# A change to a kernel

A Trainium2 kernel in Tile. Each change is traced through the code before it is run; then its result is given, and at the end why.

## The inputs

From the reference program:

~~~python
D_MODEL = 1024
BATCH = 1
SEQ = 1024
DEPTH = 1
GDN_HEADS = 4
GDN_HEAD_DIM = 128
GDN_WIDTH = GDN_HEADS * GDN_HEAD_DIM
GDN_CONV = 4
GDN_CHUNK = 64
DIL_HEADS = 8
DIL_HEAD_DIM = 64
DIL_WIDTH = DIL_HEADS * DIL_HEAD_DIM
DIL_PATTERNS = ((128, 1), (512, 4), (2048, 16))
BAND_BLOCK = 128
MIX_WIDTH = GDN_WIDTH + DIL_WIDTH
IN_COLS = 3 * GDN_WIDTH + GDN_WIDTH + 2 * GDN_HEADS + 3 * DIL_WIDTH
D_FF = 2816
FFN_CONV = 3
EPS = 1e-6
kernel_name = "hymba_gdn_dilated_convffn"
_drawn_inputs = setup_inputs
def setup_inputs(seed: int = 0) -> dict:
    key = jax.random.key(seed)
    ks = jax.random.split(key, 14)
    f32 = jnp.float32
    x = jax.random.normal(ks[0], (BATCH, SEQ, D_MODEL), f32)
    norm1_w = 1.0 + 0.02 * jax.random.normal(ks[1], (DEPTH, D_MODEL), f32)
    w_in = jax.random.normal(ks[2], (DEPTH, D_MODEL, IN_COLS), f32) * D_MODEL ** -0.5
    conv_qkv_w = jax.random.normal(ks[3], (DEPTH, GDN_CONV, 3 * GDN_WIDTH), f32) * GDN_CONV ** -0.5
    a_log = jnp.log(jax.random.uniform(ks[4], (DEPTH, GDN_HEADS), f32, 1.0, 16.0))
    dt = jnp.exp(jax.random.uniform(ks[5], (DEPTH, GDN_HEADS), f32, math.log(1e-3), math.log(1e-1)))
    dt_bias = dt + jnp.log(-jnp.expm1(-dt))
    gdn_norm_w = 1.0 + 0.02 * jax.random.normal(ks[6], (DEPTH, GDN_HEAD_DIM), f32)
    w_out = jax.random.normal(ks[7], (DEPTH, MIX_WIDTH, D_MODEL), f32) * MIX_WIDTH ** -0.5
    norm2_w = 1.0 + 0.02 * jax.random.normal(ks[8], (DEPTH, D_MODEL), f32)
    w_up = jax.random.normal(ks[9], (DEPTH, D_MODEL, 2 * D_FF), f32) * D_MODEL ** -0.5
    ffn_conv_w = jax.random.normal(ks[10], (DEPTH, FFN_CONV, 2 * D_FF), f32) * FFN_CONV ** -0.5
    w_down = jax.random.normal(ks[11], (DEPTH, D_FF, D_MODEL), f32) * D_FF ** -0.5
    final_norm_w = 1.0 + 0.02 * jax.random.normal(ks[12], (D_MODEL,), f32)
    return {"x": x, "norm1_w": norm1_w, "w_in": w_in, "conv_qkv_w": conv_qkv_w,
            "a_log": a_log, "dt_bias": dt_bias, "gdn_norm_w": gdn_norm_w, "w_out": w_out,
            "norm2_w": norm2_w, "w_up": w_up, "ffn_conv_w": ffn_conv_w, "w_down": w_down,
            "final_norm_w": final_norm_w}
def setup_inputs(seed=0):
    import zlib
    import numpy as np
    out = dict(_drawn_inputs(seed))
    spreads = {}
    factors = {'norm1_w': 3.633, 'gdn_norm_w': 6.476, 'norm2_w': 12.03, 'final_norm_w': 8.342}
    for name, (base, spread) in spreads.items():
        noise = np.random.default_rng([zlib.crc32(name.encode()), seed]).standard_normal(out[name].shape)
        drawn = base * np.exp(spread * noise) if base else spread * noise
        out[name] = __import__('jax').numpy.asarray(drawn.astype(out[name].dtype))
    for name, factor in factors.items():
        out[name] = (out[name] * factor).astype(out[name].dtype)
    return out
~~~

## The kernel

This version passes the check below. Parts that the changes do not touch are left out, as marked.

~~~python
import numpy as np
from contextlib import ExitStack
import concourse.bass as bass
import concourse.tile as tile
from concourse import mybir
F32 = mybir.dt.float32
F32R = mybir.dt.float32r
AF = mybir.ActivationFunctionType
OP = mybir.AluOpType
AX = mybir.AxisListType
PSUM = bass.MemoryType.PSUM
DRAM = bass.MemoryType.DRAM
P = 128
S = 1024
KT = 8
H = 4
NCH = 8
FT = 22
DOWN_GROUP = 2
NEG = -1.0e30
EPS = 1e-6
SLOTS = {"kT": 2, "kU": 2, "dv": 2, "dw": 2, "kt": 4, "uy": 5, "qa": 4, "ev": 2, "go": 2, "Xa": 7, "Xb": 9}
TURNS = {"kT*": ("kT", "kU"), "dv*": ("dv", "dw"), "X": ("Xa",) * 7 + ("Xb",) * 9}
HTAGS = ("kU", "kU", "dw", "dw", "kt", "kt", "kt", "kt", "uy", "uy", "uy", "uy", "uy", "qa", "qa", "qa", "qa",
         "ev", "ev", "go", "go") + ("Xa",) * 7
ATAGS = ("kU", "kU", "dw", "dw", "kt", "kt", "kt", "kt", "uy", "uy", "uy", "uy", "uy", "qa", "qa", "qa", "qa", "go",
         "go") + ("Xa",) * 7
# ... lines 28 to 35 stand in the diff
        self.free = {}
        self.ready = {}
        self.made = {}
        self.used = {}
        self.rings = {}
        self.streams = []
        self.done = set()
    def add(self, level, gen):
        self.streams.append([self.pe, level, len(self.streams), gen])
    def slot(self, tile, tag, bufs):
        ring = self.rings.setdefault(tag, [])
        name = tile.tensor.name
        self.ready[name] = self.used.get(ring[-bufs], 0.0) if len(ring) >= bufs else 0.0
        ring.append(name)
# ... lines 50 to 68 left out
    def need(self, *tiles, slack=0.0):
        return max([0.0] + [self.ready.get(t.tensor.name, 0.0) for t in tiles]) - self.pe + slack
    def until(self, name):
        while name not in self.done:
            yield 0.3
# ... lines 74 to 91 left out
    def __init__(self, wv, eng, name, fixed, per, lag=0.28):
        self.args = wv, eng, name, fixed, per, lag
    def __getattr__(self, op):
        wv, eng, name, fixed, per, lag = self.args
# ... lines 96 to 103 left out
def hybrid_layer(tc, I, out):
    nc = tc.nc
    wv = Weave()
    ve = Engine(wv, nc.vector, "vector", 0.07, 0.00105)
    ac = Engine(wv, nc.scalar, "scalar", 0.23, 0.00072)
    po_ = Engine(wv, nc.gpsimd, "gpsimd", 0.1, 0.0019)
    sy = Engine(wv, nc.sync, "sync", 0.05, 0.00142, 2.2)
    es = ExitStack()
    cp = es.enter_context(tc.tile_pool(name="cp", bufs=1))
    wp = es.enter_context(tc.tile_pool(name="wp", bufs=1))
    lp = es.enter_context(tc.tile_pool(name="lp", bufs=1))
    sp = es.enter_context(tc.tile_pool(name="sp", bufs=1))
    pp_ = es.enter_context(tc.tile_pool(name="pp", bufs=2, space=PSUM))
    dp = es.enter_context(tc.tile_pool(name="dp", bufs=1, space=DRAM))
    def tile_(pool, shape, dt, name, tag, bufs):
        return wv.slot(pool.tile(list(shape), dt, name=name, tag=tag, bufs=bufs), tag, bufs)
    turns = {}
    def A(name, tag, dt=F32, shape=(P, 1024)):
        if tag in TURNS:
            i = turns[tag] = turns.get(tag, -1) + 1
            tag = TURNS[tag][i % len(TURNS[tag])]
        return tile_(lp, shape, dt, name, tag, SLOTS[tag])
    def X(name, dt=F32R):
        return A(name, "X", dt)
    def const(name, shape, src=None):
        t = cp.tile(list(shape), F32, name=name)
        if src is not None:
            sy.dma_start(t, src)
        return t
    order = mybir.DependencyInfo(mybir.DependencyClass.NoSync, mybir.DependencyReason.DATA)
    def after(inst, anchor):
        tc.add_manual_dep(inst.ins, anchor.ins.name, order, reason="keeps a slot free until it is needed")
    def mm(dst, lhs, rhs, us, start=True, stop=True, **kw):
        tc.stamp_issue_order_token(nc.tensor.matmul(dst, lhs, rhs, start=start, stop=stop, **kw).ins, TOKEN)
        wv.product(us, dst, lhs, rhs)
    def tp(dst, src):
        tc.stamp_issue_order_token(nc.tensor.transpose(dst, src, ident).ins, TOKEN)
        wv.product(0.11, dst, src)
    def mm3(dst, lhs, rhs, first, last, **kw):
        us = 0.2135 * rhs[0].shape[-1] / 512
        mm(dst, lhs[0], rhs[0], us, first, False, **kw)
        mm(dst, lhs[0], rhs[1], us, False, False, **kw)
        mm(dst, lhs[1], rhs[0], us, False, last, **kw)
    def split(src, hi, lo):
        ac.activation(hi, src, AF.Copy)
        ve.tensor_tensor(lo, src, hi.bitcast(F32), op=OP.subtract)
    def weight(src, n=1024):
        st = tile_(wp, [P, n], F32, "wst", "wst", 2)
        sy.dma_start(st, src)
        hi = tile_(wp, [P, n], F32R, "whi", "whi", 2)
        lo = tile_(wp, [P, n], F32R, "wlo", "wlo", 2)
        split(st, hi, lo)
        return hi, lo
    def wk(src):
        return [t.rearrange("p (k m) -> p k m", k=KT) for t in weight(src)]
    n1 = const("n1", [P, KT], I["n1"])
    ident = const("ident", [P, P], I["ident"])
    mhalf = const("mhalf", [P, NCH])
    ve.memset(mhalf, -0.5)
    phalf = const("phalf", [P, NCH])
    ve.memset(phalf, 0.5)
    def rsqrt(dst, src, n):
        po_.tensor_tensor(dst, src, mhalf[:, :n], op=OP.pow)
    mixer = dp.tile([8, P, S], F32, name="mixer")
    mdram = dp.tile([H, 32, 1024], F32, name="mdram")
    xdram = dp.tile([H, 32, 1024], F32, name="xdram")
    apark = dp.tile([4, 3, P, S], F32, name="apark")
    qpark = dp.tile([H, P, S], F32, name="qpark")
# ... lines 172 to 178 stand in the diff
        while max(wv.need(*tiles), wv.slot_free(tag, 2)) > 0:
            yield max(wv.need(*tiles), wv.slot_free(tag, 2))
        return bank(tag)
    def half(i):
        return slice(i * 512, i * 512 + 512)
    def v8(t):
        return t.rearrange("p (c t) -> p c t", c=NCH)
    xs, xts = [], []
    acc = A("acc", "go")
    wk0 = []
    for k in range(KT):
        if k % 2 == 0:
            wst = tile_(wp, [P, 2, 384], F32, "wst", "wst", 2)
            sy.dma_start(wst, I["w0"][k // 2])
        xt = A("xt", ("kT*", "dv*")[k % 2])
        xts.append(xt)
        sy.dma_start(xt, I["xT"][k * P:(k + 1) * P, :])
        if k % 2 == 0:
            whi, wlo = [A(nm, "uy", F32R, (P, 2, 384)) if k < 4 else A(nm, "kt", F32R, (P, 2, 384))
                        for nm in ("whi", "wlo")]
            split(wst, whi, wlo)
            wk0.append((whi, wlo))
        hi = X("xhi")
        lo = X("xlo")
        ac.activation(hi, xt, AF.Copy, scale=n1[:, k:k + 1])
        ve.scalar_tensor_tensor(lo, xt, n1[:, k:k + 1], hi.bitcast(F32), op0=OP.mult, op1=OP.subtract)
        xs.append((hi, lo))
        sq = A("sq", "qa")
        ac.activation(sq, xt, AF.Square)
        if k == 0:
            sq0 = sq
        elif k == 1:
            po_.tensor_tensor(acc, sq0, sq, op=OP.add)
        else:
            po_.tensor_tensor(acc, acc, sq, op=OP.add)
    ones = const("ones", [P, 8])
    ve.memset(ones, 1.0)
    tri = tile_(sp, [P, P], F32, "tri", "r0", 1)
    sy.dma_start(tri, I["tri"])
# ... lines 218 to 222 left out
    gw2 = const("gw2", [P, 1])
    ve.tensor_scalar(gw2, gnw, 0.5, None, op0=OP.mult)
# ... lines 225 to 241 left out
    def norms():
# ... lines 243 to 248 left out
        for h in range(2):
            pb = yield from next_bank("atr")
# ... lines 251 to 258 left out
    def gates():
# ... lines 260 to 266 left out
        pt = yield from next_bank("atr", barow)
# ... lines 268 to 273 left out
        ve.tensor_scalar(beta, beta, 1.0, None, op0=OP.add)
# ... lines 275 to 279 left out
        ac.activation(az, az, AF.Exp, scale=-1.0)
        ac.activation(az, az, AF.Ln, bias=1.0)
        ve.scalar_tensor_tensor(az, zt, 0.0, az, op0=OP.max, op1=OP.add)
        ea = sp.tile([P, H], F32, name="ea")
        ac.activation(ea, alog, AF.Exp)
        g = sp.tile([P, NCH, H], F32, name="g")
        ve.scalar_tensor_tensor(g, az, -1.0, ea[:, None, :].to_broadcast([P, NCH, H]), op0=OP.mult,
                                       op1=OP.mult)
        pt = yield from next_bank("atr", g)
        mm(pt[:, :NCH * H], tri, g.rearrange("p c h -> p (c h)"), 0.215)
        ve.tensor_copy(gc, pt[:, :NCH * H].rearrange("p (c h) -> p c h", c=NCH))
        ac.activation(ngam, gc, AF.Exp)
        ve.tensor_scalar(ngam, ngam, -1.0, None, op0=OP.mult)
        wv.done.add("gates")
    def scaled(pair, name, by_class=False, tag="ev"):
        t = A(name, tag)
        for h in range(2):
            sl = half(h)
            if by_class:
                ve.tensor_tensor(t[:, sl].rearrange("p (n c u) -> p n u c", n=4, c=4),
                                        pair[h].rearrange("p (n u c) -> p n u c", n=4, c=4),
                                        rstdB[:, sl].rearrange("p (n u c) -> p n u c", n=4, c=4), op=OP.mult)
            else:
                ve.tensor_tensor(t[:, sl], pair[h], rstdB[:, sl], op=OP.mult)
        return t
    def conv_silu2(pair, j, name, tag):
        xr = scaled(pair, "xr") if isinstance(pair, list) else pair
        y = A(name, tag)
        ac.activation(y, xr, AF.Copy, scale=gcw[:, j, 3:4])
        for d in (1, 2, 3):
            ve.scalar_tensor_tensor(y[:, d:], xr[:, :S - d], gcw[:, j, 3 - d:4 - d], y[:, d:],
                                           op0=OP.mult, op1=OP.add)
        ac.activation(xr, y, AF.Tanh, scale=0.5)
        ve.scalar_tensor_tensor(y, xr, 1.0, y, op0=OP.add, op1=OP.mult)
        return y
    def silu2(pair, name):
        xr = scaled(pair, "xr")
        y = A(name, "ev")
        ac.activation(y, xr, AF.Tanh, scale=0.5)
        ve.scalar_tensor_tensor(y, y, 1.0, xr, op0=OP.add, op1=OP.mult)
        return y
    def small(name, bufs=2):
# ... lines 322 to 327 stand in the diff
            T["k", h] = conv_silu2(xr[h], 4 + h, "kT", "kT*")
            wv.add(3, kprep(h))
            yield wv.need(T["k", h])
    def dense():
        yield from wv.until("first")
        yield from wv.until("norms")
        wv.add(2, first_keys())
# ... lines 335 to 340 stand in the diff
            pair = []
            for hh in range(2):
                pt = bank("hf")
                yield wv.need(pt, *w)
                for k in range(KT):
                    mm3(pt, [t[:, k, :] for t in w], [t[:, half(hh)] for t in xs[k]], k == 0, k == KT - 1)
                    yield 0.0
                pair.append(pt)
            if kind == "k":
                T["k", h] = conv_silu2(pair, 4 + h, "kT", "kT*")
                wv.add(3, kprep(h))
            elif kind == "q":
                q = conv_silu2(pair, h, "qT", "qa")
                wv.add(4, qprep(h, q))
            elif kind == "v":
# ... lines 356 to 363 stand in the diff
        wv.done.add("dense")
    def tokens(src, dst, scale=None, ss=None):
        for hh in range(2):
            pt = yield from next_bank("atr", src)
            for c in range(4):
                i = 4 * hh + c
                tp(pt[:, c * P:(c + 1) * P], src[:, i * P:(i + 1) * P])
            if dst is not None and scale is None:
                ac.activation(dst[:, half(hh)], pt, AF.Copy)
            for c in range(4):
                i = 4 * hh + c
                if scale is not None:
                    ac.activation(dst[:, i * P:(i + 1) * P], pt[:, c * P:(c + 1) * P], AF.Copy,
                                         scale=scale[:, i:i + 1])
                if ss is not None:
                    sq = tile_(sp, [P, P], F32, "sq", "osq", 1)
                    ac.activation(sq, pt[:, c * P:(c + 1) * P], AF.Square, accum_out=ss[:, i:i + 1])
        return dst
    def kprep(h):
        d = G[h]
        kT = T["k", h]
        yield from wv.until("gates")
        yield wv.need(gc)
        dec = A("dec", ("dv", "dw")[h % 2])
        gend = small("gend")
        gel = small("gel")
        for hh in range(2):
            c0 = 4 * hh
            pg = yield from next_bank("atr")
            for c in range(4):
                tp(pg[:, c * P:(c + 1) * P], gc[:, c0 + c, h:h + 1].to_broadcast([P, P]))
            pv = pg.rearrange("p (c t) -> p c t", c=4)
            gcb = gc[:, c0:c0 + 4, h:h + 1]
            ve.tensor_tensor(v8(dec)[:, c0:c0 + 4, :], pv, gcb.to_broadcast([P, 4, P]), op=OP.subtract)
            ve.tensor_copy(gel[:, c0:c0 + 4], pv[:, :, P - 1])
        po_.affine_select(v8(dec), v8(dec), pattern=[[0, NCH], [1, P]], compare_op=OP.is_ge, fill=NEG,
# ... lines 400 to 402 left out
        eg = small("eg")
# ... lines 404 to 406 left out
        yield wv.need(kT, slack=SLACK)
# ... lines 408 to 411 left out
        po_.tensor_tensor(nk, ssk, phalf, op=OP.pow)
# ... lines 413 to 416 left out
        ve.tensor_tensor(ke, bp, eg, op=OP.mult)
        ve.tensor_scalar(nk, nk, 0.5, None, op0=OP.mult)
        um = A("um", "uy", shape=(P, NCH, P))
        for c0 in range(0, NCH, 4):
            pt = yield from next_bank("atr")
            for c in range(4):
                cs = slice((c0 + c) * P, (c0 + c + 1) * P)
# ... lines 424 to 432 left out
        d.update(kT=kT, dec=dec, ge=ge, nk=nk, bp=bp, ke=ke, um=um)
# ... lines 434 to 436 left out
    def qprep(h, qT):
        d = G[h]
        yield from wv.until(("k", h))
        yield wv.need(qT, slack=SLACK)
# ... lines 441 to 443 left out
        rq = small("rq", 4)
        rsqrt(rq, ssq, NCH)
        at = A("at", "qa", shape=(P, NCH, P))
        for c0 in range(0, NCH, 4):
            pt = yield from next_bank("atr")
            for c in range(4):
                cs = slice((c0 + c) * P, (c0 + c + 1) * P)
                mm(pt[:, c * P:(c + 1) * P], d["kT"][:, cs], qT[:, cs], 0.215)
            for c in range(4):
                i = c0 + c
                ve.scalar_tensor_tensor(at[:, i, :], pt[:, c * P:(c + 1) * P], d["bp"][:, i:i + 1],
                                               d["dec"][:, i * P:(i + 1) * P], op0=OP.mult, op1=OP.mult)
        sy.dma_start(atpark[h], at.rearrange("p c t -> p (c t)"))
        gamB = A("gamB", "ev")
        for hh in range(2):
            pg = yield from next_bank("atr")
            for c in range(4):
                tp(pg[:, c * P:(c + 1) * P], gc[:, 4 * hh + c, h:h + 1].to_broadcast([P, P]))
            ac.activation(gamB[:, half(hh)], pg, AF.Exp)
        po_.tensor_tensor(qT, qT, gamB, op=OP.mult)
        sy.dma_start(qpark[h], qT)
        d.update(rq=rq)
        wv.done.add(("q", h))
    def vprep(h, vT):
        yield from wv.until(("q", h))
        yield wv.need(vT, slack=SLACK)
        G[h]["vtok"] = yield from tokens(vT, A("vtok", ("dv", "dw")[h % 2]), G[h]["nk"])
        wv.done.add(("v", h))
    def forward_sub():
        mt_t = A("mt", "go")
        sy.dma_start(mt_t, mdram.rearrange("h p f -> (h p) f"))
        mt = mt_t.rearrange("p (j i) -> p j i", j=32)
        xi_t = A("xi", "go")
        xi = xi_t.rearrange("p (i c) -> p i c", i=32)
        tmp = tile_(sp, [P, 256], F32, "tmp", "t1", 2)
        po_.memset(xi, 0.0)
        po_.affine_select(xi, xi, pattern=[[1, 32], [-1, 32]], compare_op=OP.not_equal, fill=1.0, base=0,
                                channel_multiplier=0)
        for j in range(31):
            ni, ncol = 31 - j, j + 1
            tv = tmp[:, :ni * ncol].rearrange("p (i c) -> p i c", i=ni)
            po_.tensor_tensor(tv, mt[:, j, j + 1:, None].to_broadcast([P, ni, ncol]),
# ... lines 486 to 570 stand in the diff
            else:
                yield wv.need(ps, st, slack=HOP)
# ... lines 573 to 619 stand in the diff
        for i, t in ((2, vT), (0, qT), (1, kT)):
            sy.dma_start(t, apark[pi, i])
        return qT, kT, vT
    def att_values(vT):
        vn, vc = A("vn", "kt"), A("vc", "kt")
        for hh in range(2):
            for dst, fn in ((vn, lambda i: vT[:, i * P:(i + 1) * P]),
                            (vc, lambda i: vT[:, (i // 2) + 512 * (i % 2):(i // 2) + 512 * (i % 2) + 509:4])):
                pt = bank("atr")
                yield wv.need(pt, vT)
                for c in range(4):
                    tp(pt[:, c * P:(c + 1) * P], fn(4 * hh + c))
                ac.activation(dst[:, half(hh)], pt, AF.Copy)
        return vn, vc
    def attention():
        for h in range(H):
            yield from wv.until(("o", h))
        mk = A("mk", "go", shape=(P, 736))
        sy.dma_start(mk, I["mk"])
        yield from wv.until(("a", 0, 2))
# ... lines 640 to 642 left out
        def scores(it):
            n, e, qT, kT, nb = it["n"], it["e"], it["qT"], it["kT"], it["nb"]
            er = slice(64 * e, 64 * e + 64)
            ps = bank("asc")
            yield wv.need(ps, qT, kT)
            qv = qT[er, n * P:(n + 1) * P]
            k0 = max(n - 1, 0) * P
            n1_ = (n + 1) * P - k0
            mm(ps[:, :n1_], qv, kT[er, k0:k0 + n1_], 0.0017 * n1_)
            n2_ = P * nb
            for c in range(4):
                mm(ps[32 * c:32 * c + 32, n1_:n1_ + n2_], qv[:, 32 * c:32 * c + 32],
                   kT[er, c:c + 4 * (n2_ - 1) + 1:4], 0.0005 * n2_, tile_position=(64 * e, 32 * c))
            wd = n1_ + n2_
            sm = A("sm", "dv*", shape=(P, 512))
            mx = tile_(sp, [P, 4], F32, "mx", "mx", 4)
            def masked_max(src, dst, mv, init, acc_):
                ve.tensor_tensor_reduce(out=dst, in0=src, in1=mv, scale=1.0, scalar=init, op0=OP.add,
                                               op1=OP.max, accum_out=acc_)
            if n == 0 or n >= 4:
# ... lines 663 to 667 left out
                last = 0
            else:
                masked_max(ps[:, :256], sm[:, :256], mk[:, :256], NEG, mx[:, 0:1])
                masked_max(ps[:, 256:384], sm[:, 256:384], mk[:, 480 - 32 * n:608 - 32 * n], mx[:, 0:1],
                           mx[:, 1:2])
                last = 1
            ve.tensor_scalar(mx[:, 2:3], mx[:, last:last + 1], -0.125, None, op0=OP.mult)
            ac.activation(sm[:, :wd], sm[:, :wd], AF.Exp, bias=mx[:, 2:3], scale=0.125,
                                 accum_out=it["den"][:, n, e:e + 1])
            it.update(sm=sm, wd=wd, n1=n1_, k0=k0, er=er)
        def turn(it):
            sm, wd, n1_ = it["sm"], it["wd"], it["n1"]
            pp = bank("atr")
            yield wv.need(pp, sm)
            for i in range(wd // P):
                tp(pp[:, i * P:(i + 1) * P], sm[:, i * P:(i + 1) * P])
            pt = tile_(sp, [P, 256], F32, "pt", "t1", 2)
            ve.tensor_copy(pt[:, :n1_], pp[:, :n1_])
            ac.activation(it["pb"][:, it["u"]].rearrange("p b t -> p (b t)"), pp[:, n1_:wd], AF.Copy)
            it["pt"] = pt
        def values(it):
            u, er = it["u"], it["er"]
            yield wv.need(it["po"], it["pt"])
            for i in range(it["n1"] // P):
                mm(it["po"][er, u * P:(u + 1) * P], v8(it["vn"])[:, it["k0"] // P + i, er],
                   it["pt"][:, i * P:(i + 1) * P], 0.14, u == 0 and i == 0, False, skip_group_check=True)
        def merge_classes(g):
            vcv = g["vc"].rearrange("p (c b d) -> p c b d", c=4, b=2)
            po, nb = g["po"], g["nb"]
            yield wv.need(*g["pb"])
            for c in range(4):
                for b in range(nb):
                    for e in range(2):
                        er = slice(64 * e, 64 * e + 64)
                        mm(po[er].rearrange("p (u t) -> p u t", u=4)[:, :, 32 * c:32 * c + 32],
                           vcv[:, c, b, er], g["pb"][e][:, :, b, 32 * c:32 * c + 32], 0.14,
                           False, c == 3 and b == nb - 1, skip_group_check=True)
            hh = g["hh"]
            rd = tile_(sp, [P, 4, 2], F32, "rd", "rd", 2)
            ve.reciprocal(rd, g["den"][:, 4 * hh:4 * hh + 4, :])
            rb = tile_(sp, [P, 512], F32, "rb", "t2", 2)
            ve.tensor_copy(rb.rearrange("p (a d) -> p a d", a=8),
                                  rd.rearrange("p u e -> p (u e)")[:, :, None].to_broadcast([P, 8, 64]))
            g["rb"] = rb
        def normalise(g):
            po, rb, oT, hh = g["po"], g["rb"], g["oT"], g["hh"]
            pr = bank("atr")
            yield wv.need(pr, rb)
            for u in range(4):
                tp(pr[:, u * P:(u + 1) * P], rb[:, u * P:(u + 1) * P])
            ac.activation(rb, pr, AF.Copy)
            ve.tensor_tensor(
                oT[:, half(hh)].rearrange("p (n u c) -> p n c u", n=4, c=4),
                po.rearrange("p (n c u) -> p n c u", n=4, c=4),
                rb.rearrange("p (n c u) -> p n c u", n=4, c=4), op=OP.mult)
            if hh == 1:
                if g["pi"] < 3:
                    sy.dma_start(mixer[4 + g["pi"]], oT)
                else:
                    last["oT"] = oT
                wv.done.add(("o", 4 + g["pi"]))
        pipe = []
        def advance(it):
            if it is not None:
                yield from scores(it)
            pipe.insert(0, it)
            if len(pipe) > 2 and pipe[2] is not None:
                yield from turn(pipe[2])
            if len(pipe) > 3:
                done = pipe.pop()
                if done is not None:
                    yield from values(done)
                    if done["u"] == 3 and done["e"] == 1:
                        yield from merge_classes(done["g"])
                        queue.append([2, done["g"]])
            for q in list(queue):
                q[0] -= 1
                if q[0] < 0:
                    yield from normalise(q[1])
                    queue.remove(q)
        for pi in range(4):
            qT, kT, vn, vc = cur
            oT = A("oT", "ev")
            den = sp.tile([P, NCH, 2], F32, name="den", tag="den", bufs=2)
            for hh in range(2):
                nb = 1 + hh
                if hh == 1 and pi < 3:
                    yield from wv.until(("a", pi + 1, 2))
                    qkv = att_load(pi + 1)
                po = bank("ch")
                pb = [A("pb", "qa", shape=(P, 4, nb, P)) for _ in range(2)]
                if pi == 3 and hh == 1:
                    wv.done.add("last group")
                g = dict(po=po, pb=pb, nb=nb, hh=hh, pi=pi, den=den, oT=oT, vc=vc)
                for u in range(4):
                    for e in range(2):
                        yield from advance(dict(n=4 * hh + u, u=u, e=e, qT=qT, kT=kT, vn=vn, nb=nb, po=po, pb=pb[e],
                                                den=den, g=g))
            if pi < 3:
                cur = qkv[:2] + (yield from att_values(qkv[2]))
        for _ in range(6):
            yield from advance(None)
    ots = {}
    last = {}
    x1 = {}
    MORDER = (0, 4, 1, 5, 2, 6, 3, 7)
    def load_residual(m):
# ... lines 775 to 792 stand in the diff
            else:
                src = last["oT"]
            ots[i] = (X("ohi"), X("olo"))
# ... lines 796 to 804 stand in the diff
    fw = const("fw", [P, KT], I["fw"])
# ... lines 806 to 825 stand in the diff
                load_residual(MORDER[j + 2])
            elif j == 6:
                up_first()
                wv.done.add("last weights")
            residual(m)
        wv.done.add("proj")
    hb = {}
    B = {n: [None] * 4 for n in ("B11", "B21", "B22", "T1", "T2", "T3", "T4")}
    hcount = [0]
    def block(name, tag):
        t = A(name, tag, F32R, (P, 2, 512))
        return t[:, 0, :], t[:, 1, :]
# ... lines 838 to 841 left out
    def split_block(b, src):
        ac.activation(b[0], src, AF.Copy)
        ve.tensor_tensor(b[1], src, b[0].bitcast(F32), op=OP.subtract)
    def residual(m):
        for h in range(2):
            sl = half(h)
            sq = tile_(sp, [P, 512], F32, "sq2", "t2", 2)
            dst = rstdB[:, sl] if m == 0 else sq
            ac.activation(dst, x1[m][:, sl], AF.Square)
            if m:
                po_.tensor_tensor(rstdB[:, sl], rstdB[:, sl], sq, op=OP.add)
        sy.dma_start(xpark[m], x1[m])
        t = hb[m] = A("hb", "dv")
        i = m % 4
        ac.activation(t, x1[m], AF.Copy, scale=n2[:, m:m + 1])
        if m < 4:
            split_block(hblock("B11", i), t[:, half(0)])
            t1 = tile_(sp, [P, 512], F32, "t1s", "t2", 2)
            po_.tensor_tensor(t1, t[:, half(1)], t[:, half(0)], op=OP.subtract)
            split_block(hblock("T1", i), t1)
        else:
            (b11, b12), (b21, b22) = [[x[:, half(h)] for h in range(2)] for x in (hb[i], t)]
# ... lines 864 to 871 left out
    def rms2():
        yield from wv.until("proj")
        ps = yield from next_bank("hf", rstdB)
# ... lines 875 to 880 left out
        for h in range(2):
            pb = yield from next_bank("hf")
# ... lines 883 to 891 left out
            t = tile_(wp, [P, 1024], F32, "wst", "wst" if gu == 0 or n == 0 else "whi", 2)
# ... lines 893 to 900 left out
                t = tile_(wp, (P, 2, 512), F32R, name, "whi" if name == "A11" else "wlo", 2)
# ... lines 902 to 922 left out
    def up_product(n, name, pt, first=True, last=True):
# ... lines 924 to 929 left out
    def up(n, before):
# ... lines 931 to 937 left out
        if n == 0:
# ... lines 939 to 941 left out
            pb = bank("atr", "pb")
            yield from up_product(n, "P6", pb, True, False)
        else:
            pb = bank("atr", "pb")
# ... lines 946 to 948 left out
        ve.tensor_tensor(u2, p1, pb, op=OP.add)
# ... lines 950 to 955 left out
        ve.tensor_tensor(u3, p1, pb, op=OP.add)
# ... lines 957 to 967 left out
        po_.tensor_tensor(xu, xu, rstdB, op=OP.mult)
# ... lines 969 to 984 left out
        ve.tensor_tensor(yg, yg, yu, op=OP.mult)
# ... lines 986 to 1034 left out
        ac.activation(xm, xm, AF.Copy, scale=fw[:, m:m + 1])
        if m:
            po_.tensor_tensor(acc3[hh][:, sl], acc3[hh][:, sl], sq[:, sl], op=OP.add)
    def final_norm(hh, sl, tags):
# ... lines 1039 to 1046 left out
        pb = bank(tags[1])
        for c in range(n_):
            tp(pb[:, c * P:(c + 1) * P], rs[:, c:c + 1].to_broadcast([P, P]))
        for m in range(8):
            ve.tensor_tensor(x1h[m][:, sl], x1h[m][:, sl], pb[:, :sl.stop - sl.start], op=OP.mult)
            sy.dma_start(out[m * P:(m + 1) * P, 512 * hh + sl.start:512 * hh + sl.stop], x1h[m][:, sl])
    def mlp_down():
        yield from wv.until("up")
        whole = slice(0, 512)
        for hh in range(2):
            acc3[hh] = A("acc3", "ev", shape=(P, 512))
            for mg in range(2):
                pds = [bank(("hf", "ch", "asc", "atr")[2 * mg + i // 2], "dw") for i in range(4)]
                for n in range(0, FT, 2):
# ... lines 1061 to 1067 left out
                    elif mg == 0 or hh == 0:
# ... lines 1069 to 1073 left out
                    if n == 2 and hh == 1 and mg == 0:
                        final_norm(0, whole, ("asc", "atr"))
# ... lines 1076 to 1079 left out
                            down(pds[i], 4 * mg + i, j, whole, j == 0, j == FT - 1)
                if hh == mg == 1:
                    for sl in (slice(0, 256), slice(256, 512)):
                        for i in range(4):
                            for j in range(FT - LAST, FT):
                                down(pds[i], 4 + i, j, sl, False, j == FT - 1)
                            evacuate(pds[i], 4 + i, 1, sl)
                        final_norm(1, sl, ("hf", "ch"))
                else:
                    for i in range(4):
                        evacuate(pds[i], 4 * mg + i, hh, whole)
    wv.add(0, norms())
# ... lines 1092 to 1099 stand in the diff
    wv.add(0, rms2())
    wv.add(8, mlp_up())
    wv.add(8, mlp_down())
    wv.run()
    es.close()
def host_inputs(inputs):
    f = {k: np.asarray(v) for k, v in inputs.items()}
    w = f["w_in"][0]
    base = {"q": 0, "k": 512, "v": 1024, "z": 1536}
    cols = [(2056, 2568, 3080)[c[2]] + 128 * c[1] if c[0] == "a" else base[c[0]] + 128 * c[1] for c in DENSE]
    def tile_of(c):
        return w[:, c:c + 128].reshape(8, 128, 128).transpose(1, 0, 2).reshape(128, 1024)
    wi = np.stack([tile_of(c) for c in cols])
# ... lines 1113 to 1120 left out
    mult = ((d >= 0) & (d <= 128)).astype(int) + ((d >= 0) & (d % 4 == 0)).astype(int)
    win = np.choose(mult, [NEG, 0.0, 8.0 * np.log(2.0)])
# ... lines 1123 to 1148 left out
    I = {n: nc.dram_tensor(f"in_{n}", a.shape, mybir.dt.from_np(a.dtype), kind="ExternalInput").ap()
         for n, a in arrays.items()}
# ... lines 1151 to 1155 left out
~~~

## The check

Each version is built for the chip and then run in the instruction-level simulator with its race detector on. The run must end, and the outputs must be finite and agree with the reference within bounds. A version can fail by a data race, a semaphore race, a deadlock, NaN or inf, wrong values, a read of memory that it has not written, or a refusal by the build. The simulator fills memory that was never written with NaN and refuses most reads of bytes that still belong to an earlier tile. Tile gives a tile its slot at its first write; tiles of one tag take their slots in the order in which the code first writes them, while other ready work may be reordered; a deadlock over slots is found when the kernel is built.

## Change 1, to the kernel above

~~~diff
--- before.py
+++ after.py
@@ -28,8 +28,9 @@
 TOKEN = "pe"
 SLACK = 3.0
 HOP = 0.3
-DENSE = [("k", 3), ("a", 0, 0), ("a", 0, 1), ("q", 0), ("v", 0), ("q", 1), ("v", 1), ("z", 0), ("q", 2), ("v", 2),
-         ("z", 1), ("q", 3), ("v", 3), ("z", 2), ("z", 3), ("a", 0, 2)] + [("a", p, i) for p in (1, 2, 3) for i in range(3)]
+MSLACK = 0.5
+DENSE = ([("k", 3), ("a", 0, 0), ("a", 0, 1)] + [(c, h) for h in range(4) for c in "qv"] + [("a", 0, 2)]
+         + [("a", p, i) for p in (1, 2, 3) for i in range(3)] + [("z", h) for h in range(4)])
 class Weave:
     def __init__(self):
         self.pe = 0.0
@@ -172,7 +173,6 @@
     atpark = dp.tile([H, P, S], F32, name="atpark")
     xpark = dp.tile([KT, P, S], F32, name="xpark")
     upark = dp.tile([FT, P, S], F32, name="upark")
-    zpark = dp.tile([H, P, S], F32, name="zpark")
     def bank(tag, name="ps"):
         return tile_(pp_, (P, 512), F32, name, tag, 2)
     def next_bank(tag, *tiles):
@@ -322,6 +322,7 @@
         return tile_(sp, (P, NCH), F32, name, name, bufs)
     G = [dict() for _ in range(H)]
     T = {}
+    gated = {}
     def first_keys():
         xr = [scaled(pst[2 * h:2 * h + 2], "xr", tag=("ev", "ev", "qa")[h]) for h in range(3)]
         for h in range(3):
@@ -335,6 +336,8 @@
         nxt = None
         for i, col in enumerate(DENSE):
             kind, h = col[:2]
+            if kind == "z":
+                yield from wv.until(("o", h))
             w = nxt or wk(I["wi"][i])
             if i + 1 < len(DENSE):
                 nxt = wk(I["wi"][i + 1])
@@ -356,8 +359,9 @@
                 v = conv_silu2(pair, 8 + h, "vT", "qa")
                 wv.add(4, vprep(h, v))
             elif kind == "z":
-                sy.dma_start(zpark[h], silu2(pair, "zz"))
-                wv.done.add(("z", h))
+                og = gated[h] = A("og", "kT*")
+                sy.dma_start(og, mixer[h])
+                ve.tensor_tensor(og, og, silu2(pair, "zz"), op=OP.mult)
             else:
                 sy.dma_start(apark[h, col[2]], scaled(pair, "aqkv", col[2] == 0))
                 wv.done.add(col)
@@ -486,85 +490,103 @@
                                     xi[:, j, None, :ncol].to_broadcast([P, ni, ncol]), op=OP.mult)
             po_.tensor_tensor(xi[:, j + 1:, :ncol], xi[:, j + 1:, :ncol], tv, op=OP.subtract)
         anchor = sy.dma_start(xdram.rearrange("h p f -> (h p) f"), xi_t)
-        for h in range(H):
-            wv.add(2, merge(h, anchor))
-    def merge(h, anchor):
-        if h:
-            yield from wv.until(("m", h - 1))
+        for p in range(2):
+            wv.add(2, merge(p, anchor))
+    def merge(pair, anchor):
+        tag = ("asc", "ch")[pair]
         yield wv.need(xdram)
-        um = G[h].pop("um")
-        def U(c, rows, cols):
-            return um[rows, c, cols]
-        x64 = tile_(sp, [P, NCH, 64], F32, "x64", "t2", 2)
+        hs2 = (2 * pair, 2 * pair + 1)
+        yts = [G[h].pop("um") for h in hs2]
+        x64 = A("x64", "go", shape=(P, 2, NCH, 64))
         after(po_.memset(x64, 0.0), anchor)
-        xd = xdram[h].rearrange("(c r) (i j) -> r i c j", r=4, i=32)
+        xd = xdram[2 * pair:2 * pair + 2].rearrange("h (c r) (i j) -> r i (h c) j", r=4, i=32)
         for r in range(4):
-            sy.dma_start(x64[32 * r:32 * r + 32, :, 32 * (r % 2):32 * (r % 2) + 32], xd[r])
-        yt = A("yt", "uy", shape=(P, NCH, P))
-        after(po_.memset(yt, 0.0), anchor)
+            b, o = slice(32 * r, 32 * r + 32), 32 * (r % 2)
+            sy.dma_start(x64[b, :, :, o:o + 32].rearrange("p h c j -> p (h c) j"), xd[r])
         for r in range(4):
-            b = slice(32 * r, 32 * r + 32)
-            o = 32 * (r % 2)
-            ve.transpose(yt[b, :, b], x64[b, :, o:o + 32])
-        w1p = bank("asc")
-        yield wv.need(w1p, x64, yt)
-        w1v = w1p[:, :256].rearrange("p (c j) -> p c j", c=NCH)
-        w1 = tile_(sp, [P, NCH, 32], F32, "w1", "t1", 2)
-        for p in range(2):
-            a, b = slice(64 * p, 64 * p + 32), slice(64 * p + 32, 64 * p + 64)
+            b, o = slice(32 * r, 32 * r + 32), 32 * (r % 2)
+            for e in range(2):
+                ve.transpose(yts[e][b, :, b], x64[b, e, :, o:o + 32])
+        halves = [(slice(64 * p, 64 * p + 32), slice(64 * p + 32, 64 * p + 64)) for p in range(2)]
+        w1p = bank(tag)
+        yield wv.need(w1p, x64, *yts, slack=MSLACK)
+        w1v = w1p.rearrange("p (h c j) -> p h c j", h=2, c=NCH)
+        w1 = tile_(sp, [P, 2, NCH, 32], F32, "w1", "t2", 2)
+        for p, (a, b) in enumerate(halves):
+            for e in range(2):
+                for c in range(NCH):
+                    mm(w1v[b, e, c, :], yts[e][a, c, b], x64[a, e, c, 0:32], 0.05)
+            if p == 0:
+                ac.activation(w1[b], w1v[b], AF.Copy)
+            else:
+                ve.tensor_copy(w1[b], w1v[b])
+        y1p = bank(tag)
+        yield wv.need(y1p, w1, slack=MSLACK)
+        y1v = y1p.rearrange("p (h c j) -> p h c j", h=2, c=NCH)
+        for p, (a, b) in enumerate(halves):
+            for e in range(2):
+                for c in range(NCH):
+                    mm(y1v[a, e, c, :], w1[b, e, c, :], yts[e][b, c, b], 0.05)
+                    if p == 0:
+                        mm(y1v[b, e, c, :], yts[e][b, c, b], w1[b, e, c, :], 0.05)
+            for e in range(2):
+                ac.activation(yts[e][a, :, b], y1v[a, e], AF.Copy, scale=-1.0)
+        ve.tensor_scalar(x64[32:64, :, :, 0:32], y1v[32:64], -1.0, None, op0=OP.mult)
+        lo, up = slice(0, 64), slice(64, 128)
+        w2p = [bank(tag) for _ in range(2)]
+        yield wv.need(*w2p, x64, *yts, slack=MSLACK)
+        w2 = []
+        for e in range(2):
+            w2v = w2p[e].rearrange("p (c j) -> p c j", c=NCH)
             for c in range(NCH):
-                mm(w1v[b, c, :], U(c, a, b), x64[a, c, 0:32], 0.05)
-            ac.activation(w1[b], w1v[b], AF.Copy)
-        y1p = bank("asc")
-        yield wv.need(y1p, w1)
-        y1v = y1p[:, :256].rearrange("p (c j) -> p c j", c=NCH)
-        for p in range(2):
-            a, b = slice(64 * p, 64 * p + 32), slice(64 * p + 32, 64 * p + 64)
+                mm(w2v[up, c, :], yts[e][lo, c, up], x64[lo, e, c, :], 0.11)
+            w2.append(tile_(sp, [P, NCH, 64], F32, "w2", "t2", 2))
+            if e == 0:
+                ac.activation(w2[e][up], w2v[up], AF.Copy)
+            else:
+                ve.tensor_copy(w2[e][up], w2v[up])
+        for e in range(2):
+            y2p = bank(tag)
+            yield wv.need(y2p, w2[e], slack=MSLACK)
+            y2v = y2p.rearrange("p (c j) -> p c j", c=NCH)
             for c in range(NCH):
-                mm(y1v[a, c, :], w1[b, c, :], yt[b, c, b], 0.05)
-                if p == 0:
-                    mm(y1v[b, c, :], yt[b, c, b], w1[b, c, :], 0.05)
-            ac.activation(yt[a, :, b], y1v[a], AF.Copy, scale=-1.0)
-        ac.activation(x64[32:64, :, 0:32], y1v[32:64], AF.Copy, scale=-1.0)
-        lo, up = slice(0, 64), slice(64, 128)
-        w2p = bank("asc")
-        yield wv.need(w2p, x64, yt)
-        w2v = w2p.rearrange("p (c j) -> p c j", c=NCH)
-        for c in range(NCH):
-            mm(w2v[up, c, :], U(c, lo, up), x64[lo, c, :], 0.11)
-        w2 = tile_(sp, [P, NCH, 64], F32, "w2", "t2", 2)
-        ac.activation(w2[up], w2v[up], AF.Copy)
-        y2p = bank("asc")
-        yield wv.need(y2p, w2)
-        y2v = y2p.rearrange("p (c j) -> p c j", c=NCH)
-        for c in range(NCH):
-            mm(y2v[lo, c, :], w2[up, c, :], yt[up, c, up], 0.11)
-        ac.activation(yt[lo, :, up], y2v[lo], AF.Copy, scale=-1.0)
-        G[h]["yt"] = yt
-        wv.done.add(("m", h))
-    def chain_load(h):
-        qT = A("qT", "qa")
-        sy.dma_start(qT, qpark[h])
-        at = A("at", "qa", shape=(P, NCH, P))
-        sy.dma_start(at.rearrange("p c t -> p (c t)"), atpark[h])
-        return qT, at
-    def chains(odd):
-        for h in range(odd, H, 2):
-            yield from wv.until(("m", H - 1))
-            yield from wv.until(("v", max(h, 2)))
-            if h > 1:
-                yield from wv.until(("o", h - 2))
-            yield from chain(h, *chain_load(h))
-    def chain(h, qT, at):
+                mm(y2v[lo, c, :], w2[e][up, c, :], yts[e][up, c, up], 0.11)
+            if e == 0:
+                ac.activation(yts[e][lo, :, up], y2v[lo], AF.Copy, scale=-1.0)
+            else:
+                ve.tensor_scalar(yts[e][lo, :, up], y2v[lo], -1.0, None, op0=OP.mult)
+            G[hs2[e]]["yt"] = yts[e]
+            wv.done.add(("m", hs2[e]))
+    def chain_load(h, s):
+        t = A("qat", "go" if s == 1 and h < 2 else "qa", shape=(P, 2, 512))
+        sy.dma_start(t[:, 0, :], qpark[h][:, half(s)])
+        sy.dma_start(t[:, 1, :], atpark[h][:, half(s)])
+        return t
+    ct = []
+    def chain(h):
+        for i in range(H):
+            yield from wv.until(("m", i))
+            yield from wv.until(("v", i))
         d = G[h]
         kT, ktok, vtok, yt, ge, rq, ke = [d[n] for n in ("kT", "ktok", "vtok", "yt", "ge", "rq", "ke")]
-        ctag, tg = ("ch", "asc")[h % 2], str(h % 2)
-        osb = A("osb", "go")
-        ms = small("ms")
+        if not ct:
+            ct.append(A("ct", "uy", shape=(P, 8, P)))
+        sts = ct[0][:, 2 * h:2 * h + 2, :]
+        qa = chain_load(h, 0)
+        ps = bank(("asc", "ch")[h // 2])
+        ms = small("ms", 4)
+        tg = str(h)
         st = None
         for c in range(NCH):
             cs = slice(c * P, (c + 1) * P)
-            ps, pt = bank(ctag), bank(ctag)
+            if c == 2 and h < 2:
+                qb = chain_load(h, 1)
+            if c == 3 and h >= 2:
+                yield from wv.until(("c", h - 2, 3))
+                qb = chain_load(h, 1)
+            if c == 4:
+                qa = qb
+            qT, at = [qa[:, i, (c % 4) * P:(c % 4 + 1) * P] for i in range(2)]
             if c == 0:
                 r = vtok[:, cs]
                 yield wv.need(ps, vtok, yt)
@@ -573,47 +595,44 @@
                 mm(ps[:, 0:P], kT[:, cs], st, 0.215)
                 r = tile_(sp, [P, P], F32, "r", "r" + tg, 1)
                 ve.scalar_tensor_tensor(r, ps[:, 0:P], ngam[:, c, h:h + 1], vtok[:, cs], op0=OP.mult, op1=OP.add)
-                yield wv.need(pt, qT)
-                mm(pt[:, :P], qT[:, cs], st, 0.215, True, False)
                 yield wv.need(r, slack=HOP)
             mm(ps[:, P:2 * P], yt[:, c, :], r, 0.215)
             w = tile_(sp, [P, P], F32, "w", "w" + tg, 1)
             if c < NCH - 1:
-                wke = tile_(sp, [P, P], F32, "wke", "wke" + tg, 1)
+                wke = tile_(sp, [P, P], F32, "wke", "r" + tg, 1)
                 ve.tensor_scalar(wke, ps[:, P:2 * P], ke[:, c:c + 1], None, op0=OP.mult)
             ac.activation(w, ps[:, P:2 * P], AF.Copy)
             if c < NCH - 1:
                 yield wv.need(wke, slack=HOP)
                 mm(ps[:, 2 * P:3 * P], ktok[:, cs], wke, 0.215)
-                sn = tile_(sp, [P, P], F32, "sn", "sn" + tg, 2)
+                sn = sts[:, c % 2, :]
                 if c == 0:
                     ve.tensor_copy(sn, ps[:, 2 * P:3 * P])
                 else:
                     ve.scalar_tensor_tensor(sn, st, ge[:, c:c + 1], ps[:, 2 * P:3 * P], op0=OP.mult, op1=OP.add)
+            yield wv.need(w, qa, slack=HOP)
+            mm(ps[:, 3 * P:], at, w, 0.215, True, not c)
+            if c:
+                mm(ps[:, 3 * P:], qT, st, 0.215, False, True)
+            if c < NCH - 1:
                 st = sn
-            yield wv.need(pt, w, at, slack=HOP)
-            mm(pt[:, :P], at[:, c, :], w, 0.215, not c, True)
-            ac.activation(osb[:, cs], pt[:, :P], AF.Copy, scale=rq[:, c:c + 1])
+            ac.activation(vtok[:, cs], ps[:, 3 * P:], AF.Copy, scale=rq[:, c:c + 1])
             osq = tile_(sp, [P, P], F32, "osq", "osq", 1)
-            ac.activation(osq, osb[:, cs], AF.Square, accum_out=ms[:, c:c + 1])
+            ac.activation(osq, vtok[:, cs], AF.Square, accum_out=ms[:, c:c + 1])
+            wv.done.add(("c", h, c))
         ve.tensor_scalar(ms, ms, 1.0 / 128, EPS, op0=OP.mult, op1=OP.add)
         rsqrt(ms, ms, NCH)
-        po_.tensor_tensor(v8(osb), v8(osb), ms[:, :, None].to_broadcast([P, NCH, P]), op=OP.mult)
-        wv.add(1, finish(h, osb))
+        po_.tensor_tensor(v8(vtok), v8(vtok), ms[:, :, None].to_broadcast([P, NCH, P]), op=OP.mult)
+        wv.add(1, finish(h, vtok))
     def finish(h, osb):
-        yield from wv.until(("z", h))
-        yield from wv.until(("m", H - 1))
-        zs = [tile_(sp, [P, 512], F32, "zz", "t2", 2) for _ in range(2)]
         for hh in range(2):
-            sy.dma_start(zs[hh], zpark[h][:, half(hh)])
-        for hh in range(2):
-            zz = zs[hh]
             pt = yield from next_bank("atr", osb)
             for c in range(4):
                 i = 4 * hh + c
                 tp(pt[:, c * P:(c + 1) * P], osb[:, i * P:(i + 1) * P])
-            ve.scalar_tensor_tensor(zz, pt, gw2, zz, op0=OP.mult, op1=OP.mult)
-            sy.dma_start(mixer[h][:, half(hh)], zz)
+            ot = tile_(sp, [P, 512], F32, "ot", "t2", 2)
+            ac.activation(ot, pt, AF.Copy, scale=gw2)
+            sy.dma_start(mixer[h][:, half(hh)], ot)
         wv.done.add(("o", h))
     def att_load(pi):
         qT, kT, vT = [A(nm, "uy") for nm in ("qT", "kT", "vT")]
@@ -775,18 +794,14 @@
         x1[m] = A("x1", "kT")
         sy.dma_start(x1[m], I["xT"][m * P:(m + 1) * P, :])
     def mixer_splits():
-        raw = []
-        for h in range(H):
-            yield from wv.until(("o", h))
-        for h in range(H):
-            src = A("ot", "kT*")
-            sy.dma_start(src, mixer[h])
-            raw.append(src)
         yield from wv.until("dense")
+        load_residual(MORDER[0])
+        load_residual(MORDER[1])
+        wv.done.add("residual")
         for i in range(8):
             yield from wv.until(("o", i))
             if i < H:
-                src = raw[i]
+                src = gated[i]
             elif i < 7:
                 src = A("ot", "ev")
                 sy.dma_start(src, mixer[i])
@@ -796,9 +811,6 @@
             split(src, *ots[i])
             yield wv.need(*ots[i])
             wv.done.add(("ot", i))
-        load_residual(MORDER[0])
-        load_residual(MORDER[1])
-        wv.done.add("residual")
     fcw = tile_(sp, (P, 2 * FT, 3), F32, "fcw", "fcw", 1)
     sy.dma_start(fcw, I["fcw"])
     n2 = const("n2", [P, KT], I["n2"])
@@ -806,20 +818,26 @@
     def out_proj():
         yield from wv.until("dense")
         ws = [wk(I["wo"][m]) for m in MORDER[:2]]
-        for i in range(H):
-            yield from wv.until(("o", i))
+        yield from wv.until("last group")
+        yield from wv.until("residual")
+        pts = {m: [bank(t) for _ in range(2)] for m, t in zip(MORDER, ("hf", "ch"))}
+        for k in range(8):
+            yield from wv.until(("ot", k))
+            for m, w in zip(MORDER, ws):
+                for h in range(2):
+                    yield wv.need(pts[m][h], *w, *ots[k])
+                    mm3(pts[m][h], [t[:, k, :] for t in w], [t[:, half(h)] for t in ots[k]], k == 0, k == 7)
         for j, m in enumerate(MORDER):
             w = ws.pop(0)
-            pts = []
             for h in range(2):
-                pt = bank("hf")
-                yield wv.need(pt, *w)
-                for k in range(8):
-                    yield from wv.until(("ot", k))
-                    mm3(pt, [t[:, k, :] for t in w], [t[:, half(h)] for t in ots[k]], k == 0, k == 7)
-                    yield 0.0
-                if h == 0:
-                    yield from wv.until("residual")
+                if j > 1:
+                    pt = bank("hf")
+                    yield wv.need(pt, *w)
+                    for k in range(8):
+                        mm3(pt, [t[:, k, :] for t in w], [t[:, half(h)] for t in ots[k]], k == 0, k == 7)
+                        yield 0.0
+                else:
+                    pt = pts[m][h]
                 ve.tensor_tensor(x1[m][:, half(h)], x1[m][:, half(h)], pt, op=OP.add)
             if j + 2 < 8:
                 ws.append(wk(I["wo"][MORDER[j + 2]]))
@@ -1092,8 +1110,8 @@
     wv.add(1, gates())
     wv.add(9, first())
     wv.add(9, dense())
-    wv.add(1, chains(0))
-    wv.add(1, chains(1))
+    for h in range(H):
+        wv.add(1, chain(h))
     wv.add(5, attention())
     wv.add(8, out_proj())
     wv.add(0, mixer_splits())
~~~

### Trace

1. The diff, in order.
   - `DENSE` moves the four z columns to the end. `MSLACK` is new. `zpark` goes and `gated` is new.
   - The z branch waits for `("o", h)`, loads `mixer[h]` into `og` (tag `kT*`) and multiplies it by silu.
   - `merge` handles two heads on tag `asc` or `ch`. It works inside `um`, with `x64` in `go` and `w1`, `w2` in `t2`.
   - Four chains run, one bank each. State sits in `ct` (`uy`), q and at halves in `qat` (`qa`/`go`), output in `vtok`.
   - `finish` writes `ot` (`t2`).
   - `mixer_splits` loads two residuals first. `out_proj` opens four banks in `hf` and `ch`.

2. `merge` addressing. The `x64` side merges h (stride 8*64 = 512) with c (stride 64). The `xdram` side merges h (32*1024 = 32768) with c (4*1024), and 8*4096 = 32768. Both merges are legal. `x64` is 2*8*64*4 = 4096 bytes, equal to the other `go` tiles. `w1` is 2*8*32*4 = 2048 bytes and `w2` is 8*64*4 = 2048, equal to the `t2` tiles.

3. In-place `um`. Does a write destroy an operand that is still needed? `yts[e][a, c, b]` is read for w1, and `yts[e][a, :, b]` is written only after y1. `yts[e][lo, c, up]` is read for w2 and written after y2. Diagonal blocks are replaced in full by `ve.transpose`. The old `yt` was zeroed and the new one is not. The blocks under the diagonal must therefore already be zero in `um`. `affine_select(... fill=NEG)` masks `dec`, but the lines that form `um` are left out, so this stays unconfirmed.

4. Merge PSUM. `w1v` and `y1v` fill 2*8*32 = 512 floats, one bank. Every product there has start and stop set, so no accumulation depends on the bits. Writes land on quadrants b or a at fitting starts. In the y2 loop, `y2p` needs an older `w2p` bank. Both of those were read by the copies issued before the loop.

5. `t2` has two slots, and each merge makes `w1`, `w2`, `w2`. Can merge 0's second `w2` wait for merge 1's `w1` while the PE is held by merge 0's y2? That needs y2 of pair 0 ahead of y1 of pair 1 in the PE order. The streams share level 2. Pair 0 pauses at `yield wv.need(*w2p, x64, *yts, slack=MSLACK)` for its copies, a gap in which y1 of pair 1 can go. The selection loop is left out, so this is unlikely rather than excluded.

6. One chain, c=0. `r` is `vtok[:, cs]`. The products go to columns P:2P, then 2P:3P, then `at` to 3P: with start and stop. `sn` is half 0 of `sts`. The output then overwrites `vtok[:, cs]` after its last reader.
   - c=1: `r` is made from `st` (half 0), `sn` goes to half 1, and `at` starts 3P: while `qT, st` adds. No yield lies between those two products.
   - The Trainium skill's PSUM page says a start matmul clears only written bits, over its bank and quadrants, leaving data. The other three regions hold finished sums, so nothing is lost.
   - c=7: no `wke` and no `sn`; `st` is half 0, written at c=6.

7. `wke` shares tag `"r" + tg`, one slot. The product reading `r` precedes `wke`, and the product reading `wke` precedes the next `r`. `tri` also uses tag `r0`, but its reader is in `gates`, on which `v` depends through `kprep`.

8. `qat` slots. The first halves of four heads fill the four `qa` slots. Heads 0 and 1 take their second halves from `go`, after both `x64`. Heads 2 and 3 ask at c=3, after `until(("c", h - 2, 3))`. That mark follows the last reads of `qa` by the earlier head, so a slot comes free. Chunk c uses column c % 4 of the right half. `ct` is the fifth `uy` tile beside four `um`, and `att_load` comes after all `("o", h)`.

9. z path. `kT*` turns: four `xt`, four `kT`, then `og` 0 to 3 as kT, kU, kT, kU. Each waits for its head's finish, so kT of that head is read out. The product is pt*gw2 times silu, the same value as before.

10. `load_residual(0)` and `(4)` take tag `kT`, held by `og` 0 and 2, before the splits that read these are written. Does that lock? The splits need only `og` and `X` slots, and the first reader of `x1` is the add after all eight products. The loads wait, and the splits may go ahead of them. No cycle.

11. z during attention. `silu2` holds two `ev` tiles, and `oT` is one more in `ev` from the first normalise of a group pair to its second. The second z tile then waits for `oT`. A PE lock needs two further z columns (about 10 µs each by the stamped costs) to be issued inside that window of eight steps. Attention is level 5 and z level 9, so only gaps are filled. This is possible but narrow.

12. `out_proj` opens both `ch` banks after `"last group"`, while `po` of pi=3 may hold both. `slot` takes `used` as known at that moment, so `need` does not bar an early product. Products on the PE carry `TOKEN`. A `ch` product placed before the last `normalise` would wait for a bank whose release lies later in the PE order: a deadlock. The bar is `until("residual")` and `("ot", 0)`, which follow `"dense"`.
    - Is dense finished before attention ends? z is about 4*10.2 = 41 µs, and ten of the `a` columns also come late.
    - An attention step stamps about 0.44 + 0.5 + 0.44 + 0.28 + 0.2, near 1.9 µs of PE, with vector and scalar work near 1 µs. Attention is then almost PE-bound, and level 9 gets little.
    - Attention's stalls for `("a", pi+1, 2)` serve the `a` columns, not z. Dense probably ends near or after attention, and then the `ch` banks are free.
    - This leans safe, but no printed line guarantees it.

13. Weighing. Values, accumulation and slot sizes close. The riskiest new access is the pair of `ch` banks in `out_proj`, held off in practice by `yield from wv.until("dense")` through `"residual"`, and not by a direct wait on the last normalise. If it fails, a deadlock at the build would be met first. The forecast leans to a pass with real doubt.

Verdict before the run: it passes the check (chance of passing: 60 in 100).

### Result

The version deadlocked.

~~~text
DeadlockException: Deadlock detected!
Tile x1_5320 (needed by I-5321, InstDMACopy from kernel.py::103) is waiting for a slot of tag 'kT' of pool 'lp' (bufs=2); all of that tag's slots are held by og_5122, og_5252.
Tile zz_5127 (needed by I-5128, InstActivation from kernel.py::103) is waiting for a slot of tag 'ev' of pool 'lp' (bufs=2); all of that tag's slots are held by oT_4651, xr_5124.
Tile ps_5202 (needed by I-5203, InstMatmult from kernel.py::138) is waiting for a slot of tag 'hf' of pool 'pp' (bufs=2); all of that tag's slots are held by ps_5137, ps_5162.
Tile whi_5330 (needed by I-5332, InstActivation from kernel.py::103) is waiting for a slot of tag 'whi' (without tag= or offset=, a tile's tag is its name) of pool 'wp' (bufs=2); all of that tag's slots are held by whi_5133, whi_5198.
Tile wst_5476 (needed by I-5477, InstDMACopy from kernel.py::103) is waiting for a slot of tag 'wst' (without tag= or offset=, a tile's tag is its name) of pool 'wp' (bufs=2); all of that tag's slots are held by wst_5328, wst_5334.
If the tiles on a line above must be live at the same time, raise bufs= for their tag or give some of them another tag.
  line 1170, in kernel: with tile.TileContext(nc, schedule_with_timeline_sim=True) as tc:
~~~

## Trying a fix

Only `oT_4651` and `xr_5124` hold the two `ev` slots, and `zz_5127`, the second tile of `silu2` for z 0, needs a third. Counting names from `og_5122` to `x1_5320` gives four z columns and no attention code, so `oT_4651` is the pi=3 tile kept as `last["oT"]`; step 11 has it end at the second normalise. Its last reader is split 7, whose `X` slots are free only after the z products read `xs`. `ps_5202` of z 2 waits for `ps_5137` and `ps_5162` of z 1, whose `xr` waits behind `zz_5127`: a cycle. The other lines follow from it. Moving z to the end of `DENSE` set it off. `silu2` must leave `ev` one slot for `oT`. `go` fits: late in the kernel `mk` holds one of its two slots, while `pb` can fill all four of `qa`.

~~~diff
--- before.py
+++ after.py
@@ -315,5 +315,5 @@
     def silu2(pair, name):
         xr = scaled(pair, "xr")
-        y = A(name, "ev")
+        y = A(name, "go")
         ac.activation(y, xr, AF.Tanh, scale=0.5)
         ve.scalar_tensor_tensor(y, y, 1.0, xr, op0=OP.add, op1=OP.mult)
~~~

With `zz` in `go`, `ev` holds `oT` and one `xr`, and each z column can end and free its banks without split 7. The tile is 4096 bytes, the `go` size, so no space is added. In `go` it meets at most `mk` or a `qat` whose release does not need it. The x1 loads wait for the `og` splits, which need no x1. Open risks are the zeros under the diagonal of `um` and other faults the deadlock hid. Chance of passing: 70 in 100.

The patched version passed the check.

The run confirms that moving one line of `silu2` to `go` removes the slot cycle at the build; the patched version was not run on a chip. The patch cures the fault and keeps the whole change. It gives up one free `go` slot: `zz` now shares that tag with `mk` and `qat`. The cause counts only to `x1_5320`; it is the ids up to `wst_5476` that show attention was fully emitted. `oT` still holds an `ev` slot until split 7.

## Why change 1 failed

The deciding rules are slot at first write and first-write order within a tag, both given under the check. A slot taken by an earlier first write comes back only after that tile's last access, here its last reader.

Before the change the z columns stood ahead of `("a", 0, 2)` in `DENSE`, and `attention` waits for that column. No `oT` therefore existed when `silu2` took its two `ev` slots.

On a chip. The build stops while the instructions are being ordered, so no program exists and nothing reaches a chip.

On a chip. The build stops while the instructions are being ordered, so no program exists and nothing reaches a chip.

The trace in hindsight. Step 11 had the right three tiles in two slots, but took `oT` to live only "from the first normalise of a group pair to its second" and called the lock "possible but narrow". It never followed `last["oT"] = oT` to `src = last["oT"]` and `split(src, *ots[i])`. Once the last `oT` is written before z0's `zz`, no timing helps.

Step 12 guessed that dense ends near or after attention and read that as safe. For `ev`, dense ending after attention is the fatal order. Its `ch` hazard is not what the message shows, and the patched version keeps those bank lines and passes. Step 10 tested `x1` against the `og` slots but did not ask whether the first split could get its `zz`. Its statement that the splits need only `og` and `X` slots is false: splits 4 to 6 also take `ot` in `ev`, and the `X` slots come free only after the z products have read `xs`. Step 2 calls `x64` equal to the other `go` tiles, but `mk` is 736*4 = 2944 bytes; a slot has the size of the tag's largest tile, so this does no harm. Step 5's `t2` question was not what stopped this build. Step 13 therefore named the wrong access as the riskiest and leaned to a pass.

To carry over. When work is moved to the end of a kernel, list for each tag it uses every tile still live there, and follow each one to its last reader in another generator. If that reader comes, through data or tag order, after the moved work, the slots must hold both.
